# A change to a kernel

A Trainium2 kernel in Tile. Each change is traced through the code before it is run; then its result is given, and at the end why.

## The inputs

From the reference program:

~~~python
D_MODEL = 1024
BATCH = 1
SEQ = 256
DEPTH = 2
MEM_LEN = 256
HEAD_DIM = 64
LRU_WIDTH = 256
LRU_BLOCKS = 4
LRU_BLOCK = LRU_WIDTH // LRU_BLOCKS
CONV_WIDTH = 4
LRU_C = 8.0
FOX_HEADS = 8
FOX_WIDTH = FOX_HEADS * HEAD_DIM
RET_HEADS = 4
RET_WIDTH = RET_HEADS * HEAD_DIM
MIX_WIDTH = LRU_WIDTH + FOX_WIDTH + RET_WIDTH
SPLIT_SIZES = (LRU_WIDTH, LRU_WIDTH, FOX_WIDTH, FOX_WIDTH, FOX_WIDTH, FOX_HEADS, RET_WIDTH, RET_WIDTH, RET_WIDTH, RET_WIDTH)
IN_WIDTH = sum(SPLIT_SIZES)
CROSS_HEADS = 4
CROSS_HEAD_DIM = D_MODEL // CROSS_HEADS
D_FF = ((8 * D_MODEL + 3 * 256 - 1) // (3 * 256)) * 256
Q_BLOCK = 128
RET_CHUNK = 128
ROPE_THETA = 10000.0
EPS = 1e-6
NSA_HEADS = 8
NSA_KV_HEADS = 2
CMP_LEN = 32
CMP_STRIDE = 16
CMP_HIDDEN = 256
SLC_LEN = 64
SLC_TOPN = 16
NSA_WINDOW = 512
FORCE_SCORE = 1e4
SB_HEADS = 4
SWA_HEADS = 4
SWA_KV_HEADS = 2
SWA_WINDOW = 128
NUM_BUCKETS = 32
MAX_DISTANCE = 128
N_BIAS_HEADS = NSA_HEADS + SWA_HEADS
D_FF_2 = 2816
NORM_EPS = 1e-6
def setup_inputs(seed=0):
    out = dict(first_inputs(seed))
    for name, value in second_inputs(seed + 1).items():
        if name != "x":
            out[name + "_2"] = value
    return out
def setup_inputs(seed=0):
    import zlib
    import numpy as np
    out = dict(_drawn_inputs(seed))
    spreads = {}
    factors = {'post_mix_g': 2.709,
     'b_rg': 8.0,
     'b_ig': 8.0,
     'pre_cross_g': 3.152,
     'post_cross_g': 2.76,
     'pre_ffn_g': 2.673,
     'post_ffn_g': 3.909,
     'ffn1_norm_2': 8.0,
     'mix_norm_2': 8.0,
     'nsa_q_norm_2': 8.0,
     'nsa_k_norm_2': 8.0,
     'nsa_cmp_k_w1_2': 2.901,
     'nsa_cmp_k_w2_2': 2.865,
     'swa_q_norm_2': 8.0,
     'swa_k_norm_2': 8.0,
     'swa_sinks_2': 42.338,
     'ffn2_norm_2': 8.0}
    for name, (base, spread) in spreads.items():
        noise = np.random.default_rng([zlib.crc32(name.encode()), seed]).standard_normal(out[name].shape)
        drawn = base * np.exp(spread * noise) if base else spread * noise
        out[name] = __import__('jax').numpy.asarray(drawn.astype(out[name].dtype))
    for name, factor in factors.items():
        out[name] = (out[name] * factor).astype(out[name].dtype)
    return out
~~~

## The kernel

This version passes the check below. Parts that the changes do not touch are left out, as marked.

~~~python
import math
from contextlib import ExitStack
import concourse.bass as bass
import concourse.tile as tile
from concourse import mybir
from concourse._compat import with_exitstack
F32 = mybir.dt.float32
F32R = mybir.dt.float32r
BF16 = mybir.dt.bfloat16
I32 = mybir.dt.int32
AF = mybir.ActivationFunctionType
ALU = mybir.AluOpType
# ... lines 13 to 34 left out
GAIN = {"cross": 36, "ffn": 44, "ffn1": 52, "ffn2": 60}
# ... lines 36 to 41 stand in the diff
        self.raw_pool = ctx.enter_context(tc.tile_pool(name="w_raw", bufs=NRAW))
        self.pool = ctx.enter_context(tc.tile_pool(name="w_split", bufs=NPIECE))
# ... lines 44 to 49 stand in the diff
            a = min(a_chunk, k1 - k)
            ci = len(self.chunks)
            self.chunks.append((ap[k * P : (k + a) * P, c0:c1].rearrange("(a p) n -> p a n", p=P), a, b))
            for j in range(0, a, a_piece):
                n = min(a_piece, a - j)
                self.pieces.append([ci, j, n, b, split, j + n >= a, None, list(range(k + j, k + j + n)), gain])
    def start(self, n):
        self.raw = {}
        for _ in range(n):
# ... lines 59 to 63 left out
        t = self.raw_pool.tile([P, CHUNK], F32, tag="raw", name=f"raw{self.loaded}")
        v = t[:, : a * b].rearrange("p (a n) -> p a n", a=a)
        self.nc.sync.dma_start(v, ap)
        self.raw[self.loaded] = v
        self.loaded += 1
    def _make_upto(self, n):
        nc = self.nc
        n = min(n, len(self.pieces))
        while self.made < n:
            p = self.pieces[self.made]
            ci, j, a, b, split, last = p[:6]
            if ci >= self.loaded:
# ... lines 76 to 81 stand in the diff
                    flat = raw.rearrange("p a n -> p (a n)")
                    nc.scalar.copy(hi[:, : a * b], flat)
                    nc.vector.tensor_sub(lo[:, : a * b], flat, hi[:, : a * b].bitcast(F32))
                else:
                    for i, kt in enumerate(p[7]):
                        g, cs = p[8][:, kt : kt + 1], slice(i * b, (i + 1) * b)
# ... lines 88 to 93 stand in the diff
                    self._load()
# ... lines 95 to 97 left out
            self.made += 1
    def take(self):
        i = self.taken
# ... lines 101 to 106 stand in the diff
        self._make_upto(n if self.limit is None else min(n, self.limit))
    def ahead(self):
        self._make_upto(self.done_n + NPIECE)
    def allow(self, n, full=False):
        self.limit = None if n is None else self.made + n
# ... lines 112 to 115 left out
    def done(self, i):
# ... lines 117 to 122 left out
        p[6] = None
# ... lines 124 to 130 stand in the diff
    ctx.enter_context(tc.manual_schedule())
    count = [0]
    def nm(s):
        count[0] += 1
        return f"{s}_{count[0]}"
# ... lines 136 to 142 left out
    ps_aux = ctx.enter_context(tc.tile_pool(name="ps_aux", bufs=2, space=PSUM))
# ... lines 144 to 148 left out
        return ps_aux.tile([P, 512], F32, tag="aux", name=nm("aux"))
# ... lines 150 to 156 left out
        return Split(hi, lo)
# ... lines 158 to 191 stand in the diff
            pump(force=True)
    def need(T, kt, t):
        while (kt, t) not in T.ready:
            assert pump(force=True), f"nothing makes k tile {kt} of token tile {t}"
    def drain():
        while pump(force=True):
            pass
# ... lines 199 to 202 left out
    def mm_nat(dst, T, t, piece, first, last):
        hi, lo, kts, _ = piece
        b = hi.shape[2]
        for j, kt in enumerate(kts):
            need(T, kt, t)
            xs = slice(t * P, (t + 1) * P)
            for c in range(0, b, 512):
                e = min(c + 512, b)
                mm3(dst(t, c, e), T.hi[:, kt, xs], T.lo[:, kt, xs], hi[:, j, c:e], lo[:, j, c:e],
                    first and j == 0, last and j == len(kts) - 1)
    def nat_blocks(T, blocks, skew=0, after=None):
# ... lines 214 to 219 left out
        for i, n, mk, cb, st in seq:
# ... lines 221 to 223 left out
        def run(item, piece, t):
            i, n, cb, st = item
# ... lines 226 to 230 left out
        held = []
# ... lines 232 to 253 left out
    def stat_block(T, npieces, ncb, cb, dst=None):
        a = dst if dst is not None else acc()
        for i in range(npieces):
            piece = W.take()
            hi, lo, kts, idx = piece
            for j, kt in enumerate(kts):
                need(T, kt, 0)
                need(T, kt, 1)
                for c in range(ncb):
                    ps = a[:, c * S : (c + 1) * S]
                    cs = slice(c * P, (c + 1) * P)
                    first, last = i == 0 and j == 0, i == npieces - 1 and j == len(kts) - 1
# ... lines 266 to 274 left out
        for _ in gen:
            pass
    def out_rows(kt_of, npieces, tail, chain, n_fill=0, both=False, head=0, late=None):
        accs = (acc(), acc())
        dst = lambda t, c, e: accs[t][:, c:e]
        held = []
        def get(i):
            hi, lo, kts, idx = W.take()
            T, base = kt_of(kts[0])
            return T, (hi, lo, [k - base for k in kts], idx), i == 0, i == npieces - 1
# ... lines 285 to 362 left out
    def bcast_row(pool, row, n, tag, bufs=None):
# ... lines 364 to 385 left out
    def to_T(T, src, t, kt0, n, later=False):
# ... lines 387 to 400 left out
    class Norm:
        def __init__(self, g_row, T=None):
            self.g = None if g_row is None else gain(g_row)
            self.T = split_T() if T is None else T
            self.h, self.r = {}, {}
# ... lines 406 to 432 left out
    class Chain:
        def __init__(self, post_row, scale, make_next):
            self.post = None if post_row is None else gain(post_row)
            self.scale = scale
            self.next = make_next()
# ... lines 438 to 461 left out
    def ffn(norm, chain_maker, n_fill):
        T = norm.T
        with tc.tile_pool(name=nm("ffn"), bufs=2) as fp:
# ... lines 465 to 468 left out
            def gate_done(a):
                hold["g"] = []
                for t in (0, 1):
# ... lines 472 to 474 left out
                    hold["g"].append(s)
            def up_done(c0, n):
                def f(a):
                    g = hold["g"]
                    ns = []
                    for t in (0, 1):
                        y = g[t]
# ... lines 482 to 491 stand in the diff
# ... lines 492 to 502 left out
            out_rows(lambda k: (A, 0), FF // P, 4 if n_fill or chain.post is None else 5, chain, n_fill)
        return chain.next
# ... lines 505 to 552 left out
    def mixer1(l, T, cos, sin, next_maker):
        with tc.tile_pool(name=nm("mix1"), bufs=2) as mp:
# ... lines 555 to 598 left out
            def fox():
                st, nbs = {}, {}
# ... lines 601 to 605 left out
                def scores(h):
                    b, r = h // 2, (h % 2) * 64
                    nb = nbs.pop(h)
# ... lines 609 to 612 left out
                    softmax_rows(st, h, ps, nb, sums[:, :, h])
                def softmax_rows(st, h, ps, nb, sum_):
                    sc = mp.tile([P, 384], F32, tag="sc", name=nm("sc"))
                    pr = sc
                    for t, (c0, c1) in enumerate(((0, P), (P, 384))):
                        ngm = sm(1, "ngm")
                        nc.vector.tensor_tensor_reduce(sc[:, c0:c1], ps[:, c0:c1], nb[:, c0:c1], -1.0, 1e38, ALU.add, ALU.min, ngm)
                        nc.scalar.activation(pr[:, c0:c1], sc[:, c0:c1], AF.Exp, bias=ngm, scale=-1.0, accum_out=sum_[:, t : t + 1])
                    st[h] = pr
                load_nb(0)
                yield
# ... lines 624 to 629 stand in the diff
                           fv[:, :, h * 64 : h * 64 + 64])
                        if h % 4 == 3:
# ... lines 632 to 634 left out
# ... lines 635 to 651 stand in the diff
            lys = one([P, 2, S], "lys")
            def lxly_done(a):
# ... lines 654 to 656 left out
                side(lru())
            def lru():
                big = lambda tag: mp.tile([P, 2, S], F32, tag=tag, name=nm(tag), bufs=1)
# ... lines 660 to 672 stand in the diff
# ... lines 673 to 676 left out
                for b in (0, 1):
                    nc.scalar.activation(av[:, b, :], thr[:, b, :], AF.Exp, scale=sp4n[:, b : b + 1], bias=sp4n[:, b : b + 1])
# ... lines 679 to 693 stand in the diff
# ... lines 694 to 699 left out
                for kt in (0, 1):
                    for t in (0, 1):
                        M.ready.add((kt, t))
# ... lines 703 to 705 left out
            def rqk_done(a):
# ... lines 707 to 717 left out
                side(ret())
            def load_decay(h):
                t = mp.tile([P, S], F32, tag="dec", name=nm("dec"))
                o = C128["decay"][0] + h * S
# ... lines 722 to 728 stand in the diff
# ... lines 729 to 733 left out
                st = {}
                for i in range(4 + 2):
                    if i < 3:
                        decays.append(load_decay(i + 1))
                    if i >= 2:
# ... lines 739 to 746 stand in the diff
# ... lines 747 to 752 left out
                        decay = decays.pop(0)
                        nc.vector.tensor_tensor(w[:, 0:2, :], ps[:, : 2 * P].rearrange("p (a q) -> p a q", a=2),
# ... lines 755 to 761 stand in the diff
# ... lines 762 to 764 left out
# ... lines 765 to 779 stand in the diff
# ... lines 780 to 786 left out
            side(forget(fps))
            stat_block(T, 4, 4, lambda a: nc.vector.tensor_copy(fkT.rearrange("p c q -> p (c q)"), a))
            stat_block(T, 4, 4, lambda a: nc.scalar.activation(fqT.rearrange("p c q -> p (c q)"), a, AF.Copy, scale=0.125))
            side(fox())
# ... lines 791 to 820 left out
    def fill_steps(n):
# ... lines 822 to 824 left out
        for l, kind, c in todo:
            a = acc()
            for i in (0, 1):
                hi, lo, kts, idx = W.take()
                for j, kt in enumerate(kts):
# ... lines 830 to 833 left out
                    first, last = i == 0 and j == 0, i == 1 and j == len(kts) - 1
                    for b in (0, 1):
                        bs = slice(b * P, (b + 1) * P)
                        if kind == "k":
# ... lines 838 to 840 left out
                            mm(ps, lo[:, j, bs], MT.hi[:, kt, :], start=False, stop=last and b == 1)
                        else:
                            mm3(a[:, b * 512 : b * 512 + S], MT.hi[:, kt, bs], MT.lo[:, kt, bs], hi[:, j, :], lo[:, j, :], first, last)
# ... lines 844 to 853 left out
    kvd = {(l, kind): dpool.tile([4, P, 512], F32, tag=f"kv{l}{kind}", name=nm("kvd")) for l in range(DEPTH) for kind in ("k", "v")}
    def memory_norm():
        n = Norm(I["mem_norm_g"], mem["T"])
        for t in (0, 1):
            src = gpool.tile([P, D], F32, tag="h", name=nm("mem"))
            nc.sync.dma_start(src, I["mem"][0, t * P : (t + 1) * P, :])
            for _ in range(3):
# ... lines 861 to 867 stand in the diff
    def cross(l, norm, next_maker):
        T = norm.T
        with tc.tile_pool(name=nm("cross"), bufs=2) as mp:
            def load_kv(h):
                out_ = []
                for kind in ("k", "v"):
                    t = mp.tile([P, 2, S], F32, tag=f"m{kind}", name=nm(f"m{kind}"))
# ... lines 875 to 889 stand in the diff
                        mm(ps[:, t * S : (t + 1) * S], qT[:, c, t * P : (t + 1) * P], kT[:, c, :], start=c == 0, stop=c == 1)
                ngm, sums = sm(2, "ngm"), sm(2, "csum")
                nc.vector.tensor_reduce(ngm, ps.rearrange("p (t k) -> p t k", t=2), axis=AX.X, op=ALU.max, negate=True)
                for t in (0, 1):
                    nc.vector.tensor_scalar(ngm[:, t : t + 1], ngm[:, t : t + 1], norm.r[t], None, op0=ALU.mult)
                pr = mp.tile([P, 2, S], F32, tag="cpr", name=nm("cpr"))
                for t in (0, 1):
                    nc.scalar.activation(pr[:, t, :], ps[:, t * S : (t + 1) * S], AF.Exp, bias=ngm[:, t : t + 1], scale=norm.r[t], accum_out=sums[:, t : t + 1])
                ri = sm(2, "cri")
# ... lines 899 to 912 stand in the diff
                        mm(ob[:, d * S : (d + 1) * S], v[:, c, d * P : (d + 1) * P], pt[:, c, :], start=c == 0, stop=c == 1)
                ov = ob.rearrange("p (d q) -> p d q", d=2)
                put(O.hi[:, 2 * h : 2 * h + 2, :], O.lo[:, 2 * h : 2 * h + 2, :], ov)
# ... lines 916 to 926 stand in the diff
            chain = next_maker()
            finish(bias)
            out_rows(lambda k: (O, 0), 8, 4 if units["ffn", l] else 5, chain, units["ffn", l])
        return chain.next
# ... lines 931 to 958 left out
    def bias_rows(bp):
        one = lambda shape, tag: bp.tile(shape, F32, tag=tag, name=nm(tag), bufs=1)
        c32, rb, um, u = one([32, 863], "c32"), one([32, 12], "rb"), one([12, 383], "um"), one([12, 384], "u")
        for t, s_ in ((c32, c32d), (rb, I["rel_bias_2"]), (um, I["umask"])):
# ... lines 963 to 969 stand in the diff
# ... lines 970 to 982 left out
    def bias_squares(bp):
        anti = const(bp, "anti")
        hks = []
        def load(h):
            hk = bp.tile([P, 2, S], F32, tag="hk", name=nm("hk"))
            nc.sync.dma_start(hk, bass.AP(tensor=ud.tensor, offset=ud.offset + h * 384, ap=[[1, P], [384, 2], [1, S]]))
            hks.append(hk)
        load(0)
# ... lines 991 to 997 stand in the diff
            nc.scalar.copy(bt.rearrange("p h k -> p (h k)"), ps)
            nc.sync.dma_start(btiles[h : h + 2].rearrange("h p k -> p h k"), bt)
    def plan_mixer2(l):
# ... lines 1001 to 1010 left out
        for c, kv in ((0, "k"), (512, "v")):
            for k in (0, 1):
                W.plan(w, 2584 + D + c, 2584 + D + c + 512, 4 * k, 4 * k + 4, 4, 2)
                W.plan(I[f"nsa_cmp_{kv}_w1_2"][l], 0, 256, 8 * k, 8 * k + 8, 8, 4)
# ... lines 1015 to 1020 left out
    def mixer2(l, T, next_maker):
        with tc.tile_pool(name=nm("mix2"), bufs=2) as mp:
# ... lines 1023 to 1041 left out
            qT = one([P, 4, S], "qT")
# ... lines 1043 to 1083 left out
            def wkv_done(a):
# ... lines 1085 to 1087 left out
                nc.vector.tensor_copy(wv, v[:, :, P:S])
# ... lines 1089 to 1106 stand in the diff
                    for c in range(3):
# ... lines 1108 to 1114 stand in the diff
                for i in range(4 + 3):
                    if i >= 3:
# ... lines 1117 to 1128 stand in the diff
                            bias.append(load_bias(10 + i))
# ... lines 1130 to 1137 stand in the diff
                nc.scalar.activation(e8, e8, AF.Exp)
                nc.vector.tensor_add(e8, e8, sums)
                nc.vector.reciprocal(e8, e8)
# ... lines 1141 to 1147 stand in the diff
            def sqk_done(a):
# ... lines 1149 to 1151 left out
                side(both())
            def both():
                yield from sb()
                hold["sb"] = True
# ... lines 1156 to 1174 stand in the diff
                        mm(ps[:, P:S], nones, s[:, S:], start=False, stop=True)
                        mm(ps[:, S:384], lneg, s[:, S:], start=True, stop=True)
# ... lines 1177 to 1182 stand in the diff
                        ps = aux()
# ... lines 1184 to 1192 left out
# ... lines 1193 to 1202 stand in the diff
            def nq_done(a):
                n = ta()
                nc.scalar.activation(n, a, AF.Square)
                def later():
# ... lines 1207 to 1217 stand in the diff
                            turn(ps[:, r * P : (r + 1) * P], n[:, t * 512 + r * P : t * 512 + (r + 1) * P], ident)
                        nc.vector.tensor_scalar(qT[:, :, t * P : (t + 1) * P], ps.rearrange("p (r q) -> p r q", r=4), qn, 0.125, op0=ALU.mult, op1=ALU.mult)
                        yield
                hold["nq"] = later()
                side(hold["nq"])
            def nkv_done(a):
                v = halves(a)
                hold["kk"] = kk = one([P, 2, 2, P], "kk")
                finish(hold["nq"])
# ... lines 1227 to 1232 left out
                side(compress_blocks())
            def nwin_done(a):
# ... lines 1235 to 1239 left out
                side(nsa())
# ... lines 1241 to 1247 stand in the diff
# ... lines 1248 to 1250 left out
                    for g in (0, 1):
                        for u in (0, 1):
                            rs = slice(u * 64, u * 64 + 64)
# ... lines 1254 to 1260 stand in the diff
                hold["blocks_ready"] = True
            def compress_mm():
                while "blocks_ready" not in hold or "sb" not in hold:
                    pump(force=True)
# ... lines 1265 to 1267 left out
                for k in (0, 1):
                    for i in range(4):
# ... lines 1270 to 1273 left out
                        if i == 3 and k == 1:
                            side(compress_attention(a))
                        pump()
                        yield True
            def nsa():
                kk = hold["kk"]
                kv = kk.rearrange("p t b n -> p (t b n)")
# ... lines 1281 to 1299 stand in the diff
                bias = [load_bias(0), load_bias(1)]
                st = {}
                for i in range(n + 3):
                    if i >= 3:
# ... lines 1304 to 1314 stand in the diff
                        if i + 2 < n:
# ... lines 1316 to 1325 stand in the diff
# ... lines 1326 to 1333 left out
            def group_out(g):
# ... lines 1335 to 1337 left out
# ... lines 1338 to 1344 stand in the diff
            def compress_attention(a):
# ... lines 1346 to 1352 stand in the diff
# ... lines 1353 to 1355 left out
# ... lines 1356 to 1362 stand in the diff
# ... lines 1363 to 1383 left out
                nc.scalar.activation(kc[:30, 0, :], ps[:30, :64], AF.Square, scale=0.125, accum_out=ss[:30])
# ... lines 1385 to 1512 left out
    for _ in range(NRAW - 1):
# ... lines 1514 to 1527 left out
        mem["T"] = Split(mem["pool"].tile([P, 8, S], F32R, tag="mhi", name="mhi"), mem["pool"].tile([P, 8, S], F32R, tag="mlo", name="mlo"))
# ... lines 1529 to 1591 left out
def _params(inputs):
    import numpy as np
    cols = []
    for l in range(DEPTH):
# ... lines 1596 to 1600 left out
        for name in ("nsa_q_norm_2", "nsa_k_norm_2", "swa_q_norm_2", "swa_k_norm_2"):
            cols.append(np.tile(np.asarray(inputs[name][l]), 2))
# ... lines 1603 to 1613 left out
    arrays, args = {}, {}
# ... lines 1615 to 1619 left out
        args[name] = nc.dram_tensor(f"in_{name}_dram", a.shape, _mybir.dt.from_np(a.dtype), kind="ExternalInput").ap()
# ... lines 1621 to 1625 left out
~~~

## The check

Each version is built for the chip and then run in the instruction-level simulator with its race detector on. The run must end, and the outputs must be finite and agree with the reference within bounds. A version can fail by a data race, a semaphore race, a deadlock, NaN or inf, wrong values, a read of memory that it has not written, or a refusal by the build. The simulator fills memory that was never written with NaN and refuses most reads of bytes that still belong to an earlier tile. Tile gives a tile its slot at its first write; tiles of one tag take their slots in the order in which the code first writes them, while other ready work may be reordered; a deadlock over slots is found when the kernel is built. The race detector takes semaphore waits and drains, with what follows from them, as order. Queue order serves between TensorE's matmuls and transposes, except in the row-tile case below; on another engine it does not order a compute instruction's write after an earlier compute instruction's read, whatever the distance. It also counts as data races, when nothing orders them, two engines on one PSUM bank and 32-partition quadrant, reads included; two matmuls from different row tiles of one tiling mode into one bank and quadrant; and two Pool instructions in which different Q7 cores both read or both write the same 16 partitions, the cores being counted from each operand's start partition. A wait on an engine's compute instruction covers its earlier compute instructions. Most reads of SBUF or PSUM bytes last written under another tensor's name are refused, padding included.

## Change 1, to the kernel above

~~~diff
--- before.py
+++ after.py
@@ -36,6 +36,54 @@
 class Split:
     def __init__(self, hi, lo):
         self.hi, self.lo, self.ready, self.late = hi, lo, set(), {}
+class Pace:
+    FIXED = {"vector": (0.065, 1.045e-3), "scalar": (0.075, 0.86e-3), "gpsimd": (0.13, 2.15e-3)}
+    def __init__(self, nc):
+        self.nc, self.tensor, self.sync = nc, nc.tensor, nc.sync
+        self.products = 0.0
+        self.at = {}
+        self.begin()
+        for name in self.FIXED:
+            self.at[name] = 0.0
+            setattr(self, name, Paced(self, name, getattr(nc, name)))
+    def begin(self):
+        self.ready = self.end = self.products
+        self.last = "tensor"
+    def product(self, us):
+        self.products += us
+        self.ready = self.products + 0.25
+        self.end = max(self.end, self.ready)
+        self.last = "tensor"
+    def op(self, name, f, args, kwargs):
+        n = 1
+        for a in list(args[:3]) + [kwargs.get("accum_out")]:
+            shape = getattr(a, "shape", None)
+            if shape is not None:
+                k = 1
+                for s in shape[1:]:
+                    k *= s
+                n = max(n, k)
+        fixed, each = self.FIXED[name]
+        if kwargs.get("op") == ALU.pow:
+            fixed, each = 0.3, 0.165
+        start = max(self.at[name], self.products)
+        if self.last != name:
+            start = max(start, self.ready)
+        self.at[name] = start + fixed + each * n + (0.09 if kwargs.get("accum_out") is not None else 0.0)
+        self.ready = self.at[name] + 0.1
+        self.end = max(self.end, self.ready)
+        self.last = name
+class Paced:
+    def __init__(self, pace, name, engine):
+        self.pace, self.name, self.engine = pace, name, engine
+    def __getattr__(self, op):
+        f = getattr(self.engine, op)
+        if "dma" in op:
+            return f
+        def call(*args, **kwargs):
+            self.pace.op(self.name, f, args, kwargs)
+            return f(*args, **kwargs)
+        return call
 class Weights:
     def __init__(self, nc, ctx, tc):
         self.nc = nc
@@ -44,6 +92,7 @@
         self.chunks, self.pieces = [], []
         self.loaded = self.made = self.taken = self.done_n = 0
         self.limit = None
+        self.when = {}
     def plan(self, ap, c0, c1, k0, k1, a_chunk, a_piece, split=True, gain=None):
         b = c1 - c0
         for k in range(k0, k1, a_chunk):
@@ -76,6 +125,8 @@
                 return
             raw = self.raw[ci][:, j : j + a, :]
             if split:
+                before = nc.ready, nc.end, nc.last
+                nc.begin()
                 hi = self.pool.tile([P, PIECE], F32R, tag="hi", name=f"whi{self.made}")
                 lo = self.pool.tile([P, PIECE], F32R, tag="lo", name=f"wlo{self.made}")
                 if p[8] is None:
@@ -88,6 +139,8 @@
                         nc.scalar.activation(hi[:, cs], raw[:, i, :], AF.Copy, scale=g)
                         nc.vector.scalar_tensor_tensor(lo[:, cs], raw[:, i, :], g, hi[:, cs].bitcast(F32), op0=ALU.mult, op1=ALU.subtract)
                 p[6] = (hi[:, : a * b].rearrange("p (a n) -> p a n", a=a), lo[:, : a * b].rearrange("p (a n) -> p a n", a=a))
+                self.when[self.made] = nc.end
+                nc.ready, nc.end, nc.last = before
                 if last:
                     self.made += 1
                     del self.raw[ci]
@@ -101,6 +154,7 @@
         self.taken += 1
         self._make_upto(i + 1)
         assert self.made > i, "a piece is asked for before its buffers are free"
+        self.nc.products = max(self.nc.products, self.when.pop(i, 0.0))
         return self.pieces[i][6] + (self.pieces[i][7], i)
     def refill(self):
         n = self.done_n + NPIECE - 1
@@ -124,7 +178,7 @@
         self.refill()
 @with_exitstack
 def tile_two_blocks(ctx, tc, I, out, upto=None, dbg=None, start=0):
-    nc = tc.nc
+    nc = Pace(tc.nc)
     def dump(name, ap):
         if dbg and name in dbg:
             nc.sync.dma_start(dbg[name], ap)
@@ -158,34 +212,47 @@
     def put(dst_hi, dst_lo, src, engine=None):
         nc.scalar.copy(dst_hi, src)
         nc.vector.tensor_sub(dst_lo, src, dst_hi.bitcast(F32))
-    clock = [0.0]
     sides = []
     def mm(ps, a, b, start, stop):
         n = 1
         for k in b.shape[1:]:
             n *= k
-        clock[0] += n / 2400.0 * (1 if b.dtype == F32R else 4)
+        nc.product(n / 2400.0 * (1 if b.dtype == F32R else 4))
         nc.tensor.matmul(ps, a, b, start=start, stop=stop)
     def turn(ps, src, by):
-        clock[0] += 0.107
+        nc.product(0.107)
         nc.tensor.transpose(ps, src, by)
     def side(gen):
-        sides.append([gen, 0.0])
+        sides.append([gen, nc.end, False])
+    def until(t):
+        if t > nc.products:
+            yield t
     def pump(n=1, force=False):
-        moved = False
-        n = max(n, len(sides) - 1)
-        for _ in range(n):
-            ready = [i for i in sides if force or i[1] <= clock[0]]
-            if not ready:
+        def step(item):
+            sides.remove(item)
+            nc.begin()
+            try:
+                r = next(item[0])
+            except StopIteration:
+                return True
+            item[1] = nc.end if r is True else r or 0.0
+            item[2] = r is False
+            sides.append(item)
+            return r is not False
+        moved = any([step(i) for i in list(sides) if i[2]])
+        for _ in range(max(n, len(sides) - 1)):
+            ready = [i for i in sides if not i[2]]
+            due = [i for i in ready if i[1] <= nc.products]
+            if due:
+                step(due[0])
+            elif force and ready and not moved:
+                i = min(ready, key=lambda i: i[1])
+                nc.products = max(nc.products, i[1])
+                step(i)
+            else:
                 break
             moved = True
-            item = ready[0]
-            sides.remove(item)
-            try:
-                item[1] = clock[0] + (next(item[0]) or 0.0)
-                sides.append(item)
-            except StopIteration:
-                pass
+        nc.begin()
         return moved
     def finish(gen):
         while any(i[0] is gen for i in sides):
@@ -482,10 +549,10 @@
                         nc.vector.scalar_tensor_tensor(y[:, :n], a[:, t * 512 : t * 512 + n], norm.r[t], g[t][:, :n], op0=ALU.mult, op1=ALU.mult)
                         ns.append(y)
                     def later():
-                        yield 2.5
+                        yield True
                         for t in (0, 1):
                             to_T(A, ns[t], t, c0 // P, n // P)
-                            yield 1.0
+                            yield True
                     side(later())
                 return f
             def set_n(n):
@@ -624,6 +691,7 @@
                 for i in range(8 + 3):
                     if 0 <= i - 3 < 8:
                         h = i - 3
+                        yield from until(st.pop(("T at", h)))
                         if h % 4 == 0:
                             ob = obank()
                         pv(ob[:, : 2 * S].rearrange("p (t n) -> p t n", t=2)[:, :, (h % 4) * 64 : (h % 4) * 64 + 64], st.pop(("T", h)),
@@ -635,17 +703,20 @@
                             nc.vector.reciprocal(ri, sums[:, :, 4 * g_ : 4 * g_ + 4])
                             nc.vector.tensor_tensor(fo.rearrange("p t (h d) -> p (t h) d", h=4), ob.rearrange("p (a d) -> p a d", d=64),
                                                     ri.rearrange("p t h -> p (t h)").unsqueeze(2).to_broadcast([P, 8, 64]), op=ALU.mult)
-                            yield 4.0
+                            yield True
                             for t in (0, 1):
                                 to_T(M, fo[:, t, :], t, 2 + 2 * g_, 2)
                                 yield
                     if 0 <= i - 2 < 8:
+                        yield from until(st.pop(("at", i - 2)))
                         st[("T", i - 2)] = transpose_probs(mp, st.pop(i - 2))
+                        st["T at", i - 2] = nc.end
                         yield
                     if i < 8:
                         if i < 7:
                             load_nb(i + 1)
                         scores(i)
+                        st["at", i] = nc.end
                         yield
             lxf = one([P, 2 * (3 + S)], "lxp")
             lxp = lxf.rearrange("p (b q) -> p b q", b=2)
@@ -660,13 +731,13 @@
                 cv, thr, thi_, av = big("cv"), big("thr"), big("thi_"), big("av")
                 th = lxf[:, : 2 * S].rearrange("p (b q) -> p b q", b=2)
                 while not lru_consts:
-                    yield
+                    yield False
                 sp4, sp4n, hb = (lru_consts[0][:, l, c : c + n] for c, n in ((0, 2), (2, 2), (4, 4)))
                 for b in (0, 1):
                     nc.vector.tensor_scalar(cv[:, b, :], lxp[:, b, 0:S], pcol(l, 4 * b), pcol(l, 8 + b), op0=ALU.mult, op1=ALU.add)
                     for j in (1, 2, 3):
                         nc.vector.scalar_tensor_tensor(cv[:, b, :], lxp[:, b, j : j + S], pcol(l, 4 * b + j), cv[:, b, :], op0=ALU.mult, op1=ALU.add)
-                    yield 2.0 + 3.0 * b
+                    yield True
                 for g_, dst in ((0, thr), (1, thi_)):
                     ps = aux()
                     for b in (0, 1):
@@ -679,15 +750,15 @@
                     nc.scalar.activation(th[:, b, :], thr[:, b, :], AF.Tanh, scale=sp4[:, b : b + 1], bias=sp4[:, b : b + 1])
                 fl = lambda t_: t_.rearrange("p b q -> p (b q)")
                 nc.gpsimd.tensor_tensor(fl(thr), fl(lys), fl(lys), op=ALU.mult)
-                yield 2.5
+                yield True
                 nc.vector.tensor_scalar(fl(thr), fl(thr), 0.044715, 1.0, op0=ALU.mult, op1=ALU.add)
                 nc.gpsimd.tensor_tensor(fl(thr), fl(thr), fl(lys), op=ALU.mult)
                 nc.vector.scalar_tensor_tensor(fl(thi_), fl(thi_), 1.0, fl(cv), op0=ALU.add, op1=ALU.mult)
                 nc.gpsimd.tensor_tensor(fl(cv), fl(av), fl(av), op=ALU.mult)
-                yield 4.0
+                yield True
                 nc.scalar.activation(fl(thr), fl(thr), AF.Tanh, scale=math.sqrt(2.0 / math.pi))
                 nc.vector.scalar_tensor_tensor(fl(th), fl(cv), 1.0, fl(th), op0=ALU.add, op1=ALU.mult)
-                yield 1.5
+                yield True
                 nc.scalar.activation(fl(th), fl(th), AF.Sqrt)
                 nc.vector.scalar_tensor_tensor(fl(lys), fl(thr), 1.0, fl(lys), op0=ALU.add, op1=ALU.mult)
                 yield
@@ -722,7 +793,7 @@
                 nc.scalar.dma_start(t, cst[:, o : o + S])
                 return t
             def ret():
-                yield 4.0
+                yield True
                 ry, sg = (rot[:, t, :].rearrange("p (t n) -> p t n", t=2) for t in (0, 1))
                 for t in (0, 1):
                     ps = aux()
@@ -739,8 +810,9 @@
                         h = i - 2
                         if h == 0:
                             while "rvg" not in flags:
-                                yield
+                                yield False
                             ob = obank("o1")
+                        yield from until(st.pop(("at", h)))
                         pv(ob.rearrange("p (t n) -> p t n", t=2)[:, :, h * 64 : h * 64 + 64], st.pop(h), rvg[:, :, h * 64 : h * 64 + 64])
                     if i < 4:
                         b, r = i // 2, (i % 2) * 64
@@ -755,7 +827,8 @@
                                                 decay[:, :P].unsqueeze(1).to_broadcast([P, 2, P]), op=ALU.mult)
                         nc.vector.tensor_tensor(w[:, 2, :], ps[:, 2 * P : 3 * P], decay[:, P:], op=ALU.mult)
                         st[i] = (w[:, 0, :], w[:, 2, :], w[:, 1, :])
-                    yield 1.2
+                        st["at", i] = nc.end
+                    yield
                 g8 = lambda t_: t_.rearrange("p t (h d) -> p (t h) d", h=4)
                 yv = g8(ry)
                 ov = ob.rearrange("p (a d) -> p a d", d=64)
@@ -765,15 +838,15 @@
                 nc.vector.tensor_tensor(yv, ov, s8.unsqueeze(2).to_broadcast([P, 8, 64]), op=ALU.subtract)
                 nc.scalar.activation(sq, yv, AF.Square)
                 nc.scalar.activation(sg, rvg[:, :, S:], AF.Tanh, scale=0.5)
-                yield 3.5
+                yield True
                 nc.vector.tensor_reduce(v8, sq, axis=AX.X, op=ALU.add)
                 r8 = sm(8, "r8")
                 rsqrt_eps(r8, v8, 1.0 / 64)
                 nc.vector.scalar_tensor_tensor(sg, sg, 1.0, rvg[:, :, S:], op0=ALU.add, op1=ALU.mult)
-                yield 3.0
+                yield True
                 nc.vector.tensor_tensor(yv, yv, r8.unsqueeze(2).to_broadcast([P, 8, 64]), op=ALU.mult)
                 nc.vector.scalar_tensor_tensor(ry, sg, 0.5, ry, op0=ALU.mult, op1=ALU.mult)
-                yield 2.0
+                yield True
                 for t in (0, 1):
                     to_T(M, ry[:, t, :], t, 6, 2)
             nat_blocks(T, [(4, dst_tiles, fv_done)], skew=4)
@@ -861,7 +934,7 @@
                 yield
             for _ in n.steps(t, src):
                 yield
-            yield 5.0
+            yield True
             for c in (0, 1):
                 to_T(n.T, n.h[t][:, c * 512 :], t, 4 * c, 4)
                 yield
@@ -875,15 +948,14 @@
                     nc.scalar.dma_start(t.rearrange("p b n -> p (b n)"), kvd[l, kind][h])
                     out_.append(t)
                 return out_
-            kv = {0: load_kv(0)}
+            kv = {h: load_kv(h) for h in (0, 1)}
+            heads = {}
             bias = (bias_rows, bias_squares)[l](mp)
             side(bias)
             O = split_T()
             def head(h, qT):
-                yield 2.0
+                yield True
                 kT, v = kv.pop(h)
-                if h < 3:
-                    kv[h + 1] = load_kv(h + 1)
                 ps = aux()
                 for t in (0, 1):
                     for c in (0, 1):
@@ -899,14 +971,14 @@
                 nc.vector.reciprocal(ri, sums)
                 for t in (0, 1):
                     nc.vector.tensor_scalar(pr[:, t, :], pr[:, t, :], ri[:, t : t + 1], None, op0=ALU.mult)
-                yield 4.5
+                yield True
                 ps = aux()
                 for t in (0, 1):
                     for c in (0, 1):
                         turn(ps[:, c * S + t * P : c * S + (t + 1) * P], pr[:, t, c * P : (c + 1) * P], ident)
                 pt = mp.tile([P, 2, S], F32, tag="cpt", name=nm("cpt"))
                 nc.scalar.copy(pt.rearrange("p c q -> p (c q)"), ps)
-                yield 2.0
+                yield True
                 ob = obank(f"o{h % 2}")
                 for d in (0, 1):
                     for c in (0, 1):
@@ -916,11 +988,16 @@
                 for kt in (2 * h, 2 * h + 1):
                     O.ready.add((kt, 0))
                     O.ready.add((kt, 1))
+                if h < 2:
+                    kv[h + 2] = load_kv(h + 2)
             def q_done(h):
                 def f(a):
+                    if h >= 2:
+                        finish(heads[h - 2])
                     qT = mp.tile([P, 2, S], F32, tag="cqT", name=nm("cqT"))
                     nc.scalar.activation(qT.rearrange("p c q -> p (c q)"), a[:, :512], AF.Copy, scale=1.0 / 16)
-                    side(head(h, qT))
+                    heads[h] = head(h, qT)
+                    side(heads[h])
                 return f
             for h in range(4):
                 stat_block(T, 2, 2, q_done(h))
@@ -963,7 +1040,7 @@
             nc.sync.dma_start(t, s_)
         cmask = const(bp, "cmask")
         nc.gpsimd.memset(u[:, 383:], 0.0)
-        yield 12.0
+        yield nc.products + 12.0
         ps = aux()
         mm(ps[:12, :383], rb, c32[:, :383], start=True, stop=True)
         nc.vector.tensor_tensor(u[:, :383], ps[:12, :383], um, op=ALU.add)
@@ -991,7 +1068,7 @@
         for h in range(0, 12, 2):
             if h + 2 < 12:
                 load(h + 2)
-            yield 12.0 if h == 0 else 2.5
+            yield nc.products + (12.0 if h == 0 else 2.5)
             ps = aux()
             mm(ps, anti, hks.pop(0).rearrange("p h k -> p (h k)"), start=True, stop=True)
             bt = bp.tile([P, 2, S], F32, tag="bts", name=nm("bts"))
@@ -1089,18 +1166,18 @@
                 hold["wqk_ready"] = True
             def swa():
                 while "wqk_ready" not in hold or "blocks_ready" not in hold:
-                    yield
+                    yield False
                 w = hold["wqk"]
                 nc.vector.tensor_scalar(nsnk, snk, -1.0, None, op0=ALU.mult)
                 sq = ta()[:, :768]
                 nc.scalar.activation(sq, w, AF.Square)
                 s12, r12 = sm(12, "s12"), sm(12, "r12")
-                yield 2.0
+                yield True
                 nc.vector.tensor_reduce(s12, gd(sq), axis=AX.X, op=ALU.add)
                 rsqrt_eps(r12, s12, 1.0 / 64)
-                yield 3.0
+                yield True
                 nc.vector.tensor_tensor(gd(sq), gd(w), r12.unsqueeze(2).to_broadcast([P, 12, 64]), op=ALU.mult)
-                yield 2.5
+                yield True
                 for t in (0, 1):
                     ps = aux()
                     ts_ = slice(t * P, (t + 1) * P)
@@ -1108,7 +1185,7 @@
                         turn(ps[:, c * P : (c + 1) * P], sq[:, t * 384 + c * P : t * 384 + (c + 1) * P], ident)
                     nc.vector.tensor_scalar(wqT[:, :, ts_], ps[:, : 2 * P].rearrange("p (r q) -> p r q", r=2), swq, 0.125, op0=ALU.mult, op1=ALU.mult)
                     nc.vector.tensor_scalar(wkT[:, ts_], ps[:, 2 * P : 384], swk, None, op0=ALU.mult)
-                    yield 1.0
+                    yield True
                 ngm, sums = mp.tile([P, 8], F32, tag="wng", name=nm("wng")), mp.tile([P, 8], F32, tag="wsm", name=nm("wsm"))
                 bias = [load_bias(8), load_bias(9)]
                 st = {}
@@ -1117,12 +1194,15 @@
                         h = i - 3
                         if h == 0:
                             while "cmp" not in hold:
-                                yield
+                                yield False
                             ob = obank("o1")
                         g = h // 2
+                        yield from until(st.pop(("T at", h)))
                         pv(halves(ob)[:, :, h * 64 : (h + 1) * 64], st.pop(("T", h)), wv[:, :, g * 64 : (g + 1) * 64])
                     if 0 <= i - 2 < 4:
+                        yield from until(st.pop(("at", i - 2)))
                         st["T", i - 2] = turned("s", st.pop(i - 2))
+                        st["T at", i - 2] = nc.end
                         yield
                     if i < 4:
                         if i < 2:
@@ -1130,8 +1210,8 @@
                         g, r = i // 2, i % 2
                         ps = scores(wqT[:, r, :], wkT, slice(g * 64, g * 64 + 64))
                         st[i] = probs("s", ps, bias.pop(0), sums[:, 2 * i : 2 * i + 2], ngm[:, 2 * i : 2 * i + 2], nsnk[:, i : i + 1])
+                        st["at", i] = nc.end
                         yield
-                yield
                 e8 = sm(8, "e8")
                 nc.vector.tensor_tensor(e8.rearrange("p (h t) -> p h t", t=2), ngm.rearrange("p (h t) -> p h t", t=2),
                                         snk.unsqueeze(2).to_broadcast([P, 4, 2]), op=ALU.add)
@@ -1141,7 +1221,7 @@
                 y = one([P, 512], "ys")
                 for t in (0, 1):
                     nc.vector.tensor_tensor(gd(halves(y)[:, t]), gd(halves(ob)[:, t]), e8.rearrange("p (h t) -> p h t", t=2)[:, :, t : t + 1].to_broadcast([P, 4, 64]), op=ALU.mult)
-                yield 2.5
+                yield True
                 for t in (0, 1):
                     to_T(Y, halves(y)[:, t, :], t, 6, 2)
                     yield
@@ -1156,19 +1236,20 @@
                 yield from swa()
             def sb():
                 w = hold["sqk"].rearrange("p (c q) -> p c q", c=4)
-                yield 2.0
+                yield True
                 st = {}
                 for i in range(4 + 3):
                     if i >= 3:
                         h = i - 3
                         if h == 0:
                             while "wqk" not in hold:
-                                yield
-                            yield 4.0
+                                yield False
                             ob = obank("o1")
+                        yield from until(st.pop(("w at", h)))
                         wt = st.pop(("w", h))
                         pv(halves(ob)[:, :, h * 64 : (h + 1) * 64], (wt[:, :P], wt[:, P : 2 * P], wt[:, 2 * P :]), sv[:, :, h * 64 : (h + 1) * 64])
                     if 0 <= i - 2 < 4:
+                        yield from until(st.pop(("at", i - 2)))
                         z, s = st.pop(i - 2)
                         ps = aux()
                         mm(ps[:, :S], lneg, s[:, :S], start=True, stop=False)
@@ -1177,6 +1258,7 @@
                         nc.vector.tensor_tensor(z, ps[:, :384], z, op=ALU.add)
                         nc.scalar.activation(z, z, AF.Exp)
                         st["w", i - 2] = z
+                        st["w at", i - 2] = nc.end
                         yield
                     if i < 4:
                         b, rs = i // 2, slice((i % 2) * 64, (i % 2) * 64 + 64)
@@ -1193,10 +1275,11 @@
                         nc.scalar.activation(s, s, AF.Ln, bias=1.0)
                         nc.vector.scalar_tensor_tensor(s, z, 0.0, s, op0=ALU.max, op1=ALU.add)
                         st[i] = (z, s)
-                        yield 2.0
+                        st["at", i] = nc.end
+                        yield
                 y = one([P, 512], "ys")
                 nc.scalar.copy(y, ob)
-                yield 2.5
+                yield True
                 for t in (0, 1):
                     to_T(Y, halves(y)[:, t, :], t, 4, 2)
                     yield
@@ -1207,11 +1290,11 @@
                     s16, r16 = sm(16, "s16"), sm(16, "r16")
                     nc.vector.tensor_reduce(s16, gd(n), axis=AX.X, op=ALU.add)
                     rsqrt_eps(r16, s16, 1.0 / 64)
-                    yield 4.5
+                    yield True
                     for t in (0, 1):
                         nc.vector.tensor_tensor(halves(n)[:, t].rearrange("p (r g d) -> p g r d", r=4, g=2), halves(a)[:, t].rearrange("p (g r d) -> p g r d", g=2, r=4),
                                                 r16[:, t * 8 : t * 8 + 8].rearrange("p (g r) -> p g r", g=2).unsqueeze(3).to_broadcast([P, 2, 4, 64]), op=ALU.mult)
-                    yield 2.5
+                    yield True
                     for t in (0, 1):
                         ps = aux()
                         for r in range(4):
@@ -1241,7 +1324,7 @@
             def compress_blocks():
                 d = hold["dup"]
                 blocks = hold["blocks"] = t4()[:, :960].rearrange("p (k j m) -> p k j m", k=2, j=16)
-                yield 1.0
+                yield True
                 pos = pcol(l, 20, 16)
                 for k in (0, 1):
                     ps = aux()
@@ -1254,7 +1337,7 @@
                             base = ps[rs, g * S + u : g * S + S]
                             win = bass.AP(tensor=base.tensor, offset=base.offset, ap=[list(base.ap[0]), [2, 16], [16, 15]])
                             nc.vector.tensor_tensor(blocks[rs, k, :, g * 15 : g * 15 + 15], win, pos[rs].unsqueeze(2).to_broadcast([64, 16, 15]), op=ALU.add)
-                        yield 1.0
+                        yield True
                 hi, lo = (t4().bitcast(F32R)[:, :960].rearrange("p (k j m) -> p k j m", k=2, j=16) for _ in (0, 1))
                 hold["blocks_hi"], hold["blocks_lo"] = hi, lo
                 put(hi, lo, blocks)
@@ -1281,19 +1364,19 @@
                 sq = t2()
                 nc.scalar.activation(sq, kv, AF.Square)
                 nc.vector.tensor_scalar(gate, gate, 0.5, 0.5, op0=ALU.mult, op1=ALU.add)
-                yield 1.0
+                yield True
                 s8, r8 = sm(8, "s8"), sm(8, "r8")
                 nc.vector.tensor_reduce(s8, gd(sq), axis=AX.X, op=ALU.add)
                 rsqrt_eps(r8, s8, 1.0 / 64)
-                yield 3.0
+                yield True
                 nc.vector.tensor_tensor(gd(kv), gd(kv), r8.unsqueeze(2).to_broadcast([P, 8, 64]), op=ALU.mult)
-                yield 2.0
+                yield True
                 ps = aux()
                 for b in (0, 1):
                     for t in (0, 1):
                         turn(ps[:, b * S + t * P : b * S + (t + 1) * P], kk[:, t, b, :], ident)
                 nc.vector.tensor_scalar(kT, halves(ps), kn, None, op0=ALU.mult)
-                yield 2.0
+                yield True
                 sums = mp.tile([P, 2, 2, 8], F32, tag="nsm", name=nm("nsm"), bufs=1)
                 units = [(g, b, r) for g in (0, 1) for b in (0, 1) for r in range(4)]
                 n = len(units)
@@ -1304,11 +1387,14 @@
                         g, b, r = units[i - 3]
                         if r == 0:
                             ob = obank("o0")
+                        yield from until(st.pop(("T at", i - 3)))
                         pv(halves(ob)[:, :, r * 64 : (r + 1) * 64], st.pop(("T", i - 3)), vsw[:, b, :, g * 64 : (g + 1) * 64])
                         if r == 3:
                             branch_out(g, b, ob, sums)
                     if 0 <= i - 2 < n:
+                        yield from until(st.pop(("at", i - 2)))
                         st["T", i - 2] = turned("n", st.pop(i - 2))
+                        st["T at", i - 2] = nc.end
                         yield
                     if i < n:
                         g, b, r = units[i]
@@ -1316,10 +1402,11 @@
                             bias.append(load_bias(units[i + 2][0] * 4 + units[i + 2][2]))
                         ps = scores(qT[:, r, :], kT[:, b, :], slice(g * 64, g * 64 + 64))
                         st[i] = probs("n", ps, bias.pop(0), sums[:, b, :, g * 4 + r], sm(2, "ngm"))
+                        st["at", i] = nc.end
                         yield
                     if i >= 3 and units[i - 3][1:] == (1, 3):
                         while "pcT" not in hold:
-                            yield
+                            yield False
                         yield from group_out(units[i - 3][0])
             def branch_out(g, b, ob, sums):
                 c = mp.tile([P, 2, 4], F32, tag="co", name=nm("co"))
@@ -1338,7 +1425,7 @@
                 for t in (0, 1):
                     mm(ps[:, t * S : (t + 1) * S], pcT[:, t * P : (t + 1) * P], vbd[:, g * S : (g + 1) * S], start=True, stop=True)
                 nc.vector.tensor_tensor(y, ps, y, op=ALU.add)
-                yield 2.0
+                yield True
                 for t in (0, 1):
                     to_T(Y, halves(y)[:, t, :], t, 2 * g, 2)
                     yield
@@ -1346,7 +1433,7 @@
                 raw = t2()[:30]
                 nc.scalar.copy(raw, a[:30])
                 hold["cmp"] = True
-                yield 4.0
+                yield True
                 ps = aux()
                 for k in (0, 1):
                     for b in (0, 1):
@@ -1356,7 +1443,7 @@
                 fl = lambda t_: t_.rearrange("p k b m -> p (k b m)")
                 nc.scalar.activation(fl(hid), ps[:, :120], AF.Copy, scale=0.5)
                 tanh(fl(th_), ps[:, :120])
-                yield 1.0
+                yield True
                 w2 = [one([P, 2, 64], f"w2{k}") for k in (0, 1)]
                 for k, n in ((0, "k"), (1, "v")):
                     nc.sync.dma_start(w2[k], I[f"nsa_cmp_{n}_w2_2"][l].rearrange("(b p) d -> p b d", p=P))
~~~

### Trace

1. The diff in order.
- `Pace` and `Paced`: Python time models around `nc`; engine calls are forwarded and DMA calls are returned unwrapped.
- `Weights`: `when` stores a modelled end time per piece; `take` raises `products` to it.
- `nc = Pace(tc.nc)`; `mm` and `turn` call `nc.product`; `clock` goes.
- `pump`/`side`: an item becomes [generator, due time, blocked flag]; `until` is added.
- ffn `later`, memory norm, lru, ret, fox, sb, swa, nq, compress, nsa, group_out: the yields change; `"at"`, `"T at"` and `"w at"` keys are added.
- cross: K/V loads for heads 0 and 1 up front, load h+2 at the end of head h, `finish(heads[h - 2])` before `cqT`.
- bias generators: absolute instead of relative times.
No engine instruction, tag or shape is added. Instruction order across generators changes, and cross loads move.

2. Is `Pace` built in a legal order? `self.products = 0.0` and `self.at = {}` precede `self.begin()`, which reads `products`. `Paced` sets its three fields before any lookup falls to `__getattr__`. `op` reads `shape` through `getattr(a, "shape", None)`, so floats pass, and AP dimensions are integers. `setattr` provides `vector`, `scalar` and `gpsimd`; `tensor` and `sync` are direct. Apart from `Pace`'s own attributes, any other attribute of `nc` in left-out lines would fail; beside them the printed lines of the kernel body use only these five. The wrapped call passes `*args, **kwargs` unchanged and returns the result. Closed on printed lines.

3. Does the piece bookkeeping keep its state? `before = nc.ready, nc.end, nc.last` is saved after the early `return` and restored before `self.made += 1`. `self.when[self.made]` uses the index before the increment, and `take` pops `i` after `_make_upto(i + 1)`. Piece 0 is stored under 0 and popped under 0. An unsplit piece falls to the default 0.0. The `nc` handed to `Weights` is on a left-out line; `take` needs the wrapped one.

4. Can `pump` lose an item or miscount? `step` removes the item, runs it and appends it again, except on `StopIteration`. `r is True` gives `nc.end`; `None` gives 0.0, due at once; a float is an absolute time; `False` marks it blocked. Blocked items are tried first on every call. With `force`, nothing due and nothing moved yet in the call, the earliest unblocked item is stepped and `products` is raised to its time. So a forced pump always moves if an unblocked item exists. It returns False only if every item stays blocked.

5. Does `need` then assert where the old loop went on? The old blocked yield counted as movement, so if only blocked items were left, the old loop would have spun for ever. A blocked item freed by another in the same call makes `moved` true. If blocked A precedes blocked B and B sets A's flag, B has progressed and A goes on the next call. No new failing case.

6. Is a forced wait cyclic in mixer2? `compress_mm` waits for `"blocks_ready"` and `"sb"`. `"sb"` is set by `both` after `sb()`, which blocks only on `"wqk"`, a key that `swa` also reads. `swa` blocks on `"wqk_ready"` and `"blocks_ready"`, later on `"cmp"`; `compress_attention` sets `"cmp"`, and `compress_mm` starts it without needing `swa`. `nsa` blocks on `"pcT"`, made downstream of the same. These edges form no cycle.

7. Are the new keys present when popped? In fox at i = 0 only `st["at", 0]` is set. At i = 2 `("at", 0)` is popped and `("T at", 0)` set; at i = 3 `("T at", 0)` is popped. A middle trip, i = 5: `("T at", 2)` was set at i = 4 and `("at", 3)` at i = 3. The last, i = 10, pops `("T at", 7)`, set at i = 9. swa has the same distances with 4 units and nsa with n = 16: i = 18 pops 15, set at i = 17. ret pops `("at", h)` two trips after setting it. sb pops `("w at", h)` one trip after. `until` yields t only if it lies ahead. All close.

8. Do cross loads find a slot and a filled tile? `mk` and `mv` have bufs=2. Trips: loads 0 and 1 take both slots. Head 0 pops 0, reads kT in its score products and v in its last matmuls, then issues `load_kv(2)`. Every read of tile 0 is already issued, so its slot's release depends on earlier instructions only. Head 1 does the same with load 3. `q_done(2)` calls `finish(heads[0])`, so `kv[2]` exists before head 2 pops it; `q_done(3)` finishes head 1. If head 1 ends before head 0, load 3 is first written into the slot head 1 released, also free.

9. Do `cqT`, `cpr`, `cpt` and the banks stay within two? At most heads h-1 and h are live. `obank(f"o{h % 2}")` for head 2 follows all of head 0's reads in `put`. The old arrangement could begin a third head before the first had ended; the new `finish` excludes it. Can `finish` hang? `head` has no `yield False`, so a forced pump reaches it; other blocked items do not prevent that.

10. Is K/V of head 1 written before the earlier read? `kvd[l, kind][h]` is now read for h = 1 at the start of cross. The store is in left-out lines of `fill_steps`. The printed cross code fills only inside `out_rows`, after the `stat_block` loop over all four heads, so no printed fill lies between the old and new place of the load. The schedule of fills before cross is not shown.

11. Do `aux` tiles stay live across the new yields? There are two slots. In `head`, `ps` is consumed by the `cpr` activations before `yield True`, and the transposes' `ps` by the copy to `pt` before the next. In swa, nq, sb, nsa and compress each `aux()` is evacuated before the generator yields. The new yields in sb, fox and ret stand at such points too. Removing the yield before `e8` only joins two steps.

12. Could slower side work overfill a tag? In ffn, `ns` tiles live until `later` transposes them, now due at `nc.end` rather than after 2.5 us. Vector time may lead `products` through pieces made ahead, so `later` may run later than before. A third block writing its gate tile while two `later` generators are unfinished could cycle on slots. Against this, `take` raises `products` to the piece's split time, so due times cannot drift indefinitely, and each pump steps a due item if there is one. The tags and bufs of these tiles are left out, so this stays possible, not shown.

13. Shared `ta` in mixer2: `swa` takes its tile only after `"blocks_ready"`, which follows `finish(hold["nq"])` in `nkv_done`; the norm's tile is finished by then. `ys` is one buffer for sb and swa, but `both` runs them in sequence. `o1` follows the same sequence.

14. Does reordering break an accumulation or create a race? Each accumulation pair in a side is issued within one step: `pv` calls, lneg products and cross groups hold no yield inside a group. The Trainium skill's PSUM page makes a second `first_mm` in a bank harmful only to a group still open; none of these is open at a yield. Same-bank accesses on two engines are tracked by tile dependencies, which follow issue order whatever the interleaving.

15. Weighing: no certain fault appears. The riskiest new access is `load_kv(h + 2)` reusing a K/V slot; it closes by its place after the last `mm(ob...)` and by `finish(heads[h - 2])`. The remaining danger is a slot cycle under the altered interleaving in left-out tags, found at build. The forecast is a pass, with a deadlock as the likeliest alternative.

Verdict before the run: it passes the check (chance of passing: 73 in 100).

### Result

The version passed the check.

## Why change 1 passed

A near version deadlocked:

~~~text
DeadlockException: Deadlock detected!
Tile mv_236_2382 (needed by I-2383, InstDMACopy from kernel.py::948) is waiting for a slot of tag 'mv' of pool 'cross_208' (bufs=2); all of that tag's slots are held by mv_210_2074, mv_229_2343.
Tile aux_249_2450 (needed by I-2451, InstMatmult from kernel.py::224) is waiting for a slot of tag 'aux' of pool 'ps_aux' (bufs=2); all of that tag's slots are held by aux_237_2384, aux_244_2417.
Tile raw35_2516 (needed by I-2517, InstDMACopy from kernel.py::115) is waiting for a slot of tag 'raw' of pool 'w_raw' (bufs=3); all of that tag's slots are held by raw32_2196, raw33_2296, raw34_2378.
[cut]
~~~

From that version to this one:

~~~diff
--- before.py
+++ after.py
@@ -949,5 +949,6 @@
                     out_.append(t)
                 return out_
-            kv = {0: load_kv(0)}
+            kv = {h: load_kv(h) for h in (0, 1)}
+            heads = {}
             bias = (bias_rows, bias_squares)[l](mp)
             side(bias)
@@ -956,6 +957,4 @@
                 yield True
                 kT, v = kv.pop(h)
-                if h < 3:
-                    kv[h + 1] = load_kv(h + 1)
                 ps = aux()
                 for t in (0, 1):
@@ -990,9 +989,14 @@
                     O.ready.add((kt, 0))
                     O.ready.add((kt, 1))
+                if h < 2:
+                    kv[h + 2] = load_kv(h + 2)
             def q_done(h):
                 def f(a):
+                    if h >= 2:
+                        finish(heads[h - 2])
                     qT = mp.tile([P, 2, S], F32, tag="cqT", name=nm("cqT"))
                     nc.scalar.activation(qT.rearrange("p c q -> p (c q)"), a[:, :512], AF.Copy, scale=1.0 / 16)
-                    side(head(h, qT))
+                    heads[h] = head(h, qT)
+                    side(heads[h])
                 return f
             for h in range(4):
~~~

The place most likely to break was the two-slot `mk`/`mv` pair in `cross`. Tiles of a tag get slots in the order the code writes them, so a load issued while two earlier heads still have unissued reads of their tiles waits on instructions that come later in the code.

In the near version, head h issued `kv[h + 1] = load_kv(h + 1)` right after its first yield. With several heads suspended between yields, a third load could be issued before the oldest head had read its `v`. The message shows this: `mv_236_2382` waits for a slot while `mv_210_2074` and `mv_229_2343` hold both. The `aux` and `raw` waits are listed with it; likely they follow from it, though the printed message is cut and names no reader.

The version that passed loads heads 0 and 1 first and places `kv[h + 2] = load_kv(h + 2)` after head h's last `mm(ob[:, d * S : (d + 1) * S], v[:, c, ...` , so every read of the slot to be reused precedes the new write in the code. `finish(heads[h - 2])` before `cqT` makes that load exist before head h pops it, and leaves at most two heads live. The slot rule comes from the stated check; the deadlock comes from the message.

On a chip. No chip run of this version is shown, and a pass in the simulator leaves that open.

The trace in hindsight. Step 8 decided it, with step 9 for `finish` and the two live heads. Step 9's "The old arrangement could begin a third head before the first had ended; the new `finish` excludes it" is sound, and step 8's "if head 1 ends before head 0, load 3 is first written into the slot head 1 released, also free" holds too; recounted, tiles 0 and 1 fill both slots and each later load follows its own head's reads. Step 12 rested on left-out `bufs` and its worry did not occur in the build. Steps 2, 3 and 10 leaned on left-out lines; the pass settles them for this build and simulator only.

To carry over. When suspended generators share a pool tag, check that each new tile's first write is issued after all reads of the tile whose slot it takes, under any interleaving the pump allows; moving a prefetch to the end of its owner and finishing that owner first does this.
